# A change to a kernel

A Trainium2 kernel in raw Bass. Each change is traced through the code before it is run; then its result is given, and at the end why.

## The inputs

From the reference program:

~~~python
D_MODEL = 1024
BATCH = 1
SEQ = 128
DEPTH = 2
DEC_BATCH = 1
DEC_SEQ = 512
PAST_LEN = 128
GRID_W = 64
ROPE_BASE = 10000.0
NORM_EPS = 1e-6
NEG_INF = -1e30
QBLOCK = 128
N_BRANCH = 4
BRANCH_W = 256
RET_H = 4
RET_DK = 64
RET_DV = 64
RET_CHUNK = 128
WIN_HQ = 4
WIN_HKV = 2
WIN_HD = 64
WINDOW = 128
WIN_BLOCK = 128
DIFF_H = 4
DIFF_D = 32
DIFF_DV = 2 * DIFF_D
MLA_H = 4
MLA_NOPE = 64
MLA_ROPE = 32
MLA_V = 64
MLA_QRANK = 256
MLA_KVRANK = 128
D_FF = 2816
CONV_W = 3
IN_SPLITS = (RET_H * RET_DK, RET_H * RET_DK, RET_H * RET_DV, RET_H * RET_DV, WIN_HQ * WIN_HD, WIN_HKV * WIN_HD, WIN_HKV * WIN_HD, DIFF_H * 2 * DIFF_D, DIFF_H * 2 * DIFF_D, DIFF_H * DIFF_DV, MLA_QRANK, MLA_KVRANK, MLA_ROPE)
IN_WIDTH = sum(IN_SPLITS)
kernel_name = 'hybrid_diffusion_step'
~~~

The reference program's inputs, by name, type and shape:

~~~text
x_prompt: float32 [1, 128, 1024]
x_sample: float32 [1, 512, 1024]
state_ret: float32 [1, 2, 2, 4, 64, 64]
cache_win_k: float32 [1, 2, 128, 2, 64]
cache_win_v: float32 [1, 2, 128, 2, 64]
cache_diff_k: float32 [1, 2, 128, 4, 64]
cache_diff_v: float32 [1, 2, 128, 4, 64]
cache_mla_ckv: float32 [1, 2, 128, 128]
cache_mla_krope: float32 [1, 2, 128, 32]
c: float32 [1, 1024]
c_ctx: float32 [1024]
w_mod: float32 [2, 1024, 6144]
b_mod: float32 [2, 6144]
g_mix: float32 [2, 1024]
w_in: float32 [2, 1024, 2720]
ret_decay: float32 [2, 2, 4]
win_sink: float32 [2, 4]
diff_lambda: float32 [2, 4, 32]
g_diff: float32 [2, 64]
g_mla_q: float32 [2, 256]
w_mla_uq: float32 [2, 256, 384]
g_mla_kv: float32 [2, 128]
w_mla_ukv: float32 [2, 128, 512]
w_branch: float32 [2, 4, 256, 1024]
w_gate: float32 [2, 1024, 4096]
b_gate: float32 [2, 4096]
w_out: float32 [2, 1024, 1024]
g_ffn: float32 [2, 1024]
w_up: float32 [2, 1024, 5632]
b_up: float32 [2, 5632]
w_conv: float32 [2, 3, 5632]
b_conv: float32 [2, 5632]
w_down: float32 [2, 2816, 1024]
g_final: float32 [1024]
~~~

## The kernel

This version passes the check below. Parts that the changes do not touch are left out, as marked.

~~~python
import math
from contextlib import ExitStack
import numpy as np
import concourse.bass as bass
from concourse import mybir
F32 = mybir.dt.float32
F32R = mybir.dt.float32r
ACT = mybir.ActivationFunctionType
ALU = mybir.AluOpType
AX = mybir.AxisListType
P = 128
D = 1024
KD = D // P
DEPTH = 2
CTX = 128
LAT = 512
TOK = CTX + LAT
T = TOK // P
NL = LAT // P
HALF = TOK // 2
PAST = 128
KEYS = TOK + PAST
# ... lines 23 to 26 left out
FFT = D_FF // P
# ... lines 28 to 30 left out
SCALES = {1: 64 ** -0.5, 2: 32 ** -0.5, 3: 96 ** -0.5}
BANK = 512
PADDED = TOK + 2
# ... lines 34 to 47 left out
def shape_constants():
# ... lines 49 to 53 left out
    row, col = i[:, None], i[None, :]
# ... lines 55 to 86 left out
UNITS = weight_units()
# ... lines 88 to 95 left out
HEADS = [(br, t, h) for br in (1, 2, 3) for t in range(T) for h in range(4)]
MAPS = []
for a, (br, t, h) in enumerate(HEADS):
    MAPS += [(a, c) for c in range(2 if br == 2 else 1)]
FIRST_MAP = [next(m for m, (b, _) in enumerate(MAPS) if b == a) for a in range(len(HEADS))]
N_MAPS, N_HEADS = len(MAPS), len(HEADS)
def window_blocks(t):
    if t == 0:
        return [(0, None)]
    near = [(b, "mprev" if b < t else "mnext" if b > t else None) for b in (t - 1, t, t + 1) if 1 <= b <= NL]
    return near + [(T, None)]
def key_blocks(br, t):
    if br == 1:
        return [b for b, _ in window_blocks(t)]
    return [0] if t == 0 else list(range(1, T + 1))
def build(nc, a, outs):
# ... lines 112 to 114 left out
    with ctx:
# ... lines 116 to 125 left out
        h_hi, h_lo = at("h_hi", [P, KD, TOK], F32R), at("h_lo", [P, KD, TOK], F32R)
# ... lines 127 to 146 left out
        sink = at("sink", [P, 4])
# ... lines 148 to 157 left out
        stat = at("stat", [P, 7, 8])
# ... lines 159 to 164 left out
        z5 = at("z5", [P, T, 160], offset=Z0)
        z_mq = at("z_mq", [P, T, 384], offset=Z1)
        v_mla = at("v_mla", [P, T + 1, BW], offset=Z0 + T * 160 * 4)
        rope_tmp = {1: at("rope1", [P, NL, 384], offset=TMP), 2: at("rope2", [P, NL, 512], offset=FM + 12288),
# ... lines 169 to 214 left out
        def c(name, lo=0, hi=None):
            s, n = where[name]
            return const[:, s + lo:s + (n if hi is None else hi)]
        ident = c("ident")
        ps = ctx.enter_context(nc.psum_tensor("ps", [P, 8 * BANK], F32))
        def state_of(r, n):
            return state0[:, r] if n == (0, NL - 1)[r] else states[:, r, n]
        def bank(b, lo=0, hi=BANK):
            return ps[:, b * BANK + lo:b * BANK + hi]
# ... lines 224 to 231 left out
        BMOD, GMIX, GFFN, BGATE, BUP, BCONV, WCONV = 0, 48, 56, 64, 96, 140, (184, 228, 272)
# ... lines 233 to 252 left out
        z_mm, z_done = Signal("in_product", 6 * T), Signal("z_ready", 6 * T)
        branch_loaded = [Signal(f"branch_loaded{i}", 32) for i in range(2)]
        cache_out = Signal("cache_written", 16 * 10)
# ... lines 256 to 265 left out
        rope_done = Signal("roped", 3)
        qk_mm, qk_done = Signal("qk_transposed", 7), Signal("qk_ready", 7)
        s_mm, bias_done, exp_done = Signal("scores", N_MAPS), Signal("softmax_bias", N_MAPS), Signal("exponents", N_MAPS)
# ... lines 269 to 271 left out
        prep_in, prep_act, prep_done = Signal("mla_sums"), Signal("mla_by_scalar", 2), Signal("mla_normed")
        MLA_ITEMS = 4 + T + 4 + (T + 1) + 4
        mla_mm, mla_done = Signal("mla_product", MLA_ITEMS), Signal("mla_ready", MLA_ITEMS)
# ... lines 275 to 284 left out
        vstep, vstart = Signal("vector_step"), Signal("vector_start")
        def counts(li):
            def now(sig, k):
                assert k > 0
                return li * sig.per + k
# ... lines 290 to 351 left out
        def unit_cols(u):
            _, k, n = unit_shape[u]
# ... lines 354 to 358 left out
        SPLITS = [u for u, unit in enumerate(UNITS) if unit[2]]
# ... lines 360 to 369 left out
        def parts_released(s):
            kind, i, _ = UNITS[SPLITS[s]]
# ... lines 372 to 381 left out
        def _(sp):
# ... lines 383 to 433 left out
            sp.dma_start(g_fin[:], a["g_final"].unsqueeze(0).to_broadcast([P, D])).then_inc(gfin.sem, 16)
# ... lines 435 to 440 left out
        def _(pool):
# ... lines 442 to 453 left out
        def _(pe):
            mm, tr = nc.tensor.matmul, nc.tensor.transpose
            pe.wait_ge(start_loaded.sem, 80)
            tr(bank(7, 0, 16), crow[:, :], ident[0:16, 0:16]).then_inc(cond_t.sem, 1)
            for k in range(KD):
# ... lines 459 to 464 left out
            pe.wait_ge(xin_done.sem, KD)
            pe.wait_ge(cond_done.sem, 3)
            pe.wait_ge(made.sem, 3)
            with pe.Fori(0, DEPTH) as li:
                now = counts(li)
                nxt = {"u": 0, "s": 0}
                def raw_unit(kind):
# ... lines 472 to 475 left out
                    _, k, n = unit_shape[u]
                    return raw[u % RAW][:, 0:k * n].rearrange("p (k n) -> p k n", k=k)
                def split_unit(kind):
# ... lines 479 to 483 left out
                    _, k, n = unit_shape[u]
                    return [w[s % WS][:, 0:k * n].rearrange("p (k n) -> p k n", k=k) for w in (w_hi, w_lo)]
                def product3(outs2, w_hl, w_at, x_hl, x_at, first, final):
                    for q, (wi, xi) in enumerate(((0, 0), (0, 1), (1, 0))):
                        for out, at_ in zip(outs2, x_at):
                            ins = mm(out, w_at(w_hl[wi]), at_(x_hl[xi]), start=first and q == 0, stop=final and q == 2)
                    return ins
                def mod_unit(i):
                    w_hl = split_unit("mod")
# ... lines 493 to 495 left out
                    for k in range(KD):
                        for q in range(2):
                            last = mm(ps[0:4, c0:c0 + 256], cond_r[:, k, :], w_hl[q][:, k, :],
                                      start=k == 0 and q == 0, stop=k == KD - 1 and q == 1)
                    last.then_inc(mod_mm.sem, 1)
                def mod_transpose(i):
# ... lines 502 to 504 left out
                    for m in range(2):
                        c0 = mod_t_col(i) + 2 * m
                        last = mm(ps[:, c0:c0 + 2], mod_row[0:4, i % 2, m * P:(m + 1) * P], c("fold")[0:4, :], start=True, stop=True)
                    last.then_inc(mod_t.sem, 1)
                def token_sums(i):
                    pe.wait_ge(ss_done[i].sem, now(ss_done[i], 1))
                    for t in range(T):
                        last = mm(bank(4, t, t + 1), ss[:, t * P:(t + 1) * P], ones[:, 0:1], start=True, stop=True)
                    last.then_inc(ss_mm.sem, 1)
                def spread_rstd(i):
                    pe.wait_ge(diag_done.sem, now(diag_done, i + 1))
                    for t in range(T):
                        last = mm(bank(6, t * P, t * P + P), ones[:], diag[:, t, :], start=True, stop=True)
                    last.then_inc(bc_mm.sem, 1)
                def in_product(g):
# ... lines 520 to 538 stand in the diff
                    for c2 in range(2):
                        for t in range(T):
                            last = tr(bank(2 * c2, t * P, t * P + P), o_tm[:, t, c2 * P:(c2 + 1) * P], ident)
                        last.then_inc(ot_mm.sem, 1)
                def attention(br):
                    head0 = 4 * T * (br - 1)
                    for i in range(STEPS):
                        if i < 4 * T:
                            a_ = head0 + i
                            _, t, h = HEADS[a_]
                            for m2 in range(2 if br == 2 else 1):
                                m = FIRST_MAP[a_] + m2
# ... lines 551 to 553 left out
                                for col, k0, n in score_runs(key_blocks(br, t)):
                                    last = mm(bank(b, col, col + n), query(br, t, h, m2), keys(br, h, m2, k0, n),
                                              start=True, stop=True)
                                last.then_inc(s_mm.sem, 1)
                        if 1 <= i <= 4 * T:
                            a_ = head0 + i - 1
                            m = FIRST_MAP[a_]
# ... lines 561 to 564 left out
                            if a_:
                                pe.wait_ge(pt_done.sem, now(pt_done, a_))
                            for j in range(len(key_blocks(br, HEADS[a_][1]))):
                                last = tr(bank(4, j * P, j * P + P), probs[:, m % 4, j * P:(j + 1) * P], ident)
                            last.then_inc(pt_mm.sem, 1)
                        if 2 <= i <= 4 * T + 1:
                            a_ = head0 + i - 2
                            _, t, h = HEADS[a_]
                            pe.wait_ge(pt_done.sem, now(pt_done, a_ + 1))
                            if h == 0 and a_:
# ... lines 575 to 578 left out
                            kb = key_blocks(br, t)
                            for j, b in enumerate(kb):
                                last = mm(bank(6, 64 * h, 64 * h + 64), probs_t[:, a_ % 2, j, :], values(br, b, h),
# ... lines 582 to 589 left out
                for s, (n, c0) in enumerate(((96, 0), (88, 96), (88, 184), (44, 272))):
# ... lines 591 to 603 left out
                for t in range(T):
                    pe.wait_ge(z_done.sem, now(z_done, t + 1))
                    if t >= 2:
                        pe.wait_ge(rt_done.sem, now(rt_done, t - 1))
                    else:
                        pe.wait_ge(z_done.sem, now(z_done, t + 3))
# ... lines 610 to 612 left out
                for t in range(T):
                    pe.wait_ge(kd_done.sem, now(kd_done, t + 1))
                    pe.wait_ge(z_done.sem, now(z_done, T + t + 1))
# ... lines 616 to 750 left out
                for mp in range(4):
                    wb = w_br[mp % 2]
                    for n in range(NB):
                        w_hl = split_unit("gate")
# ... lines 755 to 781 left out
                for mp in range(4):
                    w_hl = split_unit("out")
# ... lines 784 to 797 left out
                for g, (j0, nj) in enumerate(UP_GROUPS):
                    for j in range(j0, j0 + nj):
                        w_hl = split_unit("up")
# ... lines 801 to 816 left out
                    for mp in range(4):
                        w_hl = split_unit("down")
# ... lines 819 to 844 left out
        def _(sc):
# ... lines 846 to 851 left out
            with sc.Fori(0, DEPTH) as li:
# ... lines 853 to 870 left out
                def norm(i):
# ... lines 872 to 882 left out
                    for k in range(KD):
# ... lines 884 to 886 left out
                        for w, (c0, c1) in enumerate(((0, CTX), (CTX, TOK))):
                            ins = act_(hf[:, k % 2, c0:c1], t1[:, k % 2, c0:c1], ACT.Identity, bias=mod[:, 24 * i + k, w:w + 1],
# ... lines 889 to 891 left out
                        act_(h_hi[:, k, :], hf[:, k % 2, :], ACT.Copy).then_inc(hh_done.sem, 1)
                def take_z(g):
                    n, b0 = G_COLS[g][1], 5 if g in (1, 4) else 0
                    for t in range(T):
                        sc.wait_ge(z_mm.sem, now(z_mm, T * g + t + 1))
                        dst = z5[:, t, :] if g == 5 else z[{1: 1, 4: 1}.get(g, 0)][:, t, :]
                        act_(dst, bank((b0 + t) % 8, 0, n), ACT.Copy).then_inc(z_done.sem, 1)
                def store(dst, src):
                    sc.dma_start(dst, src).then_inc(cache_out.sem, 16)
# ... lines 901 to 904 left out
                def attention(br):
                    head0 = 4 * T * (br - 1)
                    for i in range(STEPS):
                        if i < 4 * T:
                            a_ = head0 + i
                            _, t, h = HEADS[a_]
                            nk = P * len(key_blocks(br, t))
                            for m2 in range(2 if br == 2 else 1):
                                m = FIRST_MAP[a_] + m2
                                sc.wait_ge(bias_done.sem, now(bias_done, m + 1))
                                if m >= 4:
                                    sc.wait_ge(pt_mm.sem, now(pt_mm, MAPS[m - 4][0] + 1))
                                bias = stat[:, 1, m % 8:m % 8 + 1]
                                if br == 1:
                                    act_(stat[:, 3, m % 8:m % 8 + 1], sink[:, h:h + 1], ACT.Exp, bias=bias)
                                act_(probs[:, m % 4, 0:nk], bank(2 * (m % 2), 0, nk), ACT.Exp, bias=bias, scale=SCALES[br],
                                     accum_out=stat[:, 2, m % 8:m % 8 + 1]).then_inc(exp_done.sem, 1)
                        if 1 <= i <= 4 * T:
                            a_ = head0 + i - 1
                            nk = P * len(key_blocks(br, HEADS[a_][1]))
                            sc.wait_ge(pt_mm.sem, now(pt_mm, a_ + 1))
                            if a_ >= 2:
                                sc.wait_ge(pv_mm.sem, now(pv_mm, a_ - 1))
                            act_(probs_t[:, a_ % 2].rearrange("p b q -> p (b q)")[:, 0:nk], bank(4, 0, nk), ACT.Copy)\
# ... lines 929 to 972 left out
                sc.wait_ge(z_done.sem, now(z_done, 3 * T))
# ... lines 974 to 976 left out
                round_unit()
                take_o(0)
                for r in range(3):
                    sc.wait_ge(qk_mm.sem, now(qk_mm, r + 1))
                    if r == 2:
                        for half_ in range(2):
                            for g in range(2):
                                ins = act_(wk_t[64 * half_:64 * half_ + 64, g, :], ps[64 * g:64 * g + 64, 0:KEYS], ACT.Copy)
                        ins.then_inc(qk_done.sem, 1)
                    else:
                        act_(wq_t[:, r, :], bank(4 + 2 * r, 0, TOK), ACT.Copy).then_inc(qk_done.sem, 1)
                sc.wait_ge(cache_out.sem, now(cache_out, 16 * 4))
                attention(1)
                sc.wait_ge(cache_out.sem, now(cache_out, 16 * 6))
                round_unit()
                take_z(3)
                round_unit()
                sc.wait_ge(z_done.sem, now(z_done, 4 * T))
                store(o_diff_k[0, one].rearrange("l p h d -> p (l h d)"), z[0][:, 0, 256:512])
                take_z(4)
                sc.wait_ge(z_done.sem, now(z_done, 5 * T))
                store(o_diff_v[0, one].rearrange("l p h d -> p (l h d)"), z[1][:, 0, 0:256])
                round_unit()
                round_unit()
                take_o(1)
# ... lines 1002 to 1008 left out
                sc.wait_ge(cache_out.sem, now(cache_out, 16 * 8))
                take_z(5)
                round_unit()
                sc.wait_ge(z_done.sem, now(z_done, 6 * T))
# ... lines 1013 to 1017 left out
                act_(sq_kv[:], z5[:, :, 0:128], ACT.Square).then_inc(prep_act.sem, 1)
# ... lines 1019 to 1022 left out
                sc.wait_ge(prep_done.sem, now(prep_done, 1))
                store(o_ckv[0, one].rearrange("l p d -> p (l d)"), z5[:, 0, 0:128])
                store(o_krope[0, one].rearrange("l p d -> p (l d)"), z5[:, 0, 128:160])
                k = 0
                def take(dst, rows_, n, src=None):
# ... lines 1028 to 1030 left out
                    act_(dst, ps[0:rows_, b * BANK:b * BANK + n] if src is None else src(b), ACT.Copy).then_inc(mla_done.sem, 1)
# ... lines 1032 to 1035 left out
                take(mk_t[64:96, :, :], 32, KEYS, lambda b: ps[0:32, b * BANK:b * BANK + KEYS].unsqueeze(1).to_broadcast([32, 4, KEYS]))
                for t in range(T):
                    take(z_mq[:, t, :], P, 384)
# ... lines 1039 to 1073 left out
                for g, (j0, nj) in enumerate(UP_GROUPS):
                    for j in range(j0, j0 + nj):
# ... lines 1076 to 1079 left out
                        for part in range(2):
                            bias = vcol[:, BUP + FFT * part + j:BUP + FFT * part + j + 1]
                            u = u_pad[:, j % 2, part, :]
                            for d0, b, c0, n in ((1, 0, 0, CTX), (2 + CTX, 0, CTX, HALF - CTX), (2 + HALF, 1, 0, HALF)):
                                ins = act_(u[:, d0:d0 + n], bank(s4 + 2 * part + b, c0, c0 + n), ACT.Identity, bias=bias)
                        ins.then_inc(up_done.sem, 1)
# ... lines 1086 to 1091 left out
                        if j >= ACT_SLOTS:
                            before = next(g_ for g_, (a0, n_) in enumerate(UP_GROUPS) if a0 <= j - ACT_SLOTS < a0 + n_)
# ... lines 1094 to 1099 left out
                sc.wait_ge(cache_out.sem, now(cache_out, 16 * 10))
# ... lines 1101 to 1103 left out
            sc.wait_ge(cache_out.sem, DEPTH * cache_out.per)
        @block.vector
        def _(ve):
            V = nc.vector
            tt, ts, stt = V.tensor_tensor, V.tensor_scalar, V.scalar_tensor_tensor
            V.memset(ones[:], 1.0).then_inc(made.sem, 1)
            V.memset(eps_c[:], EPS).then_inc(made.sem, 1)
            V.memset(lam_init[:], LAM0).then_inc(made.sem, 1)
            ve.wait_ge(made.sem, 3)
            ve.wait_ge(cond_t.sem, 1)
            V.tensor_copy(cond[:], bank(7, 0, 16)).then_inc(cond_raw.sem, 1)
            ve.wait_ge(cond_sig.sem, 1)
            ve.wait_ge(cond_raw.sem, 1)
            tt(cond[:], cond[:], stat[:, 0:2, :].rearrange("p a b -> p (a b)"), ALU.mult).then_inc(cond_done.sem, 1)
            ve.wait_ge(cond_done.sem, 1)
            cond_k = cond[:].rearrange("p (w k) -> p k w", w=2)
            V.tensor_copy(cond_r[:, :, 0:2], cond_k).then_inc(cond_done.sem, 1)
            ve.wait_ge(cond_done.sem, 2)
            tt(cond_r[:, :, 2:4], cond_k, cond_r[:, :, 0:2].bitcast(F32), ALU.subtract).then_inc(cond_done.sem, 1)
            base = ve.alloc_register("vector_base")
            ve.reg_mov(base, 0)
            for k in range(KD):
# ... lines 1126 to 1130 left out
                if k:
                    tt(ss[:], ss[:], sq[:], ALU.add).then_inc((vstart if k < KD - 1 else ss_done[0]).sem, 1)
            with ve.Fori(0, DEPTH) as li:
                now = counts(li)
                step = Steps(ve.snap(base))
                def take_mod(i):
                    ve.wait_ge(mod_t.sem, now(mod_t, i + 1))
                    c0 = mod_t_col(i)
                    tt(mod[:, 2 * i:2 * i + 2, :], ps[:, c0:c0 + 4].rearrange("p (m w) -> p m w", m=2),
                       vcol[:, BMOD + 2 * i:BMOD + 2 * i + 2].unsqueeze(2).to_broadcast([P, 2, 2]), ALU.add).then_inc(mod_done.sem, 1)
# ... lines 1141 to 1145 left out
                def scale(i):
                    g0 = (GMIX, GFFN)[i]
                    stt(scl[:, i], mod[:, 24 * i + 8:24 * i + 16, :], 1.0, vcol[:, g0:g0 + 8].unsqueeze(2).to_broadcast([P, 8, 2]),
                        ALU.add, ALU.mult).then_inc(scl_done.sem, 1)
                def rstd(i):
                    ve.wait_ge(rms_done.sem, now(rms_done, i + 1))
                    V.reciprocal(st5[:, 1, 0:T], st5[:, 0, 0:T]).then_inc(vstep.sem, 1)
                    ve.wait_ge(vstep.sem, step())
                    tt(diag[:], ident.unsqueeze(1).to_broadcast([P, T, P]), st5[:, 1, 0:T].unsqueeze(2).to_broadcast([P, T, P]), ALU.mult)\
                        .then_inc(diag_done.sem, 1)
                def norm(i):
                    ve.wait_ge(bc_mm.sem, now(bc_mm, i + 1))
                    for k in range(KD + 1):
                        if k < KD:
                            if k >= 2:
                                ve.wait_ge(hf_done.sem, now(hf_done, 8 * i + k - 1))
                            tt(t1[:, k % 2, :], x[:, k, :], bank(6, 0, TOK), ALU.mult).then_inc(t1_done.sem, 1)
                        if k:
# ... lines 1164 to 1184 stand in the diff
                            m = FIRST_MAP[a_]
                            ve.wait_ge(exp_done.sem, now(exp_done, m + 2))
                            c0, p0, p1 = m % 8, m % 4, (m + 1) % 4
                            V.reciprocal(stat[:, 4, c0:c0 + 1], stat[:, 2, c0 + 1:c0 + 2]).then_inc(vstep.sem, 1)
                            V.tensor_copy(dden[:, (a_ // 4) % 2, a_ % 4:a_ % 4 + 1], stat[:, 2, c0:c0 + 1])
                            ve.wait_ge(vstep.sem, step())
                            stt(stat[:, 5, c0:c0 + 1], stat[:, 4, c0:c0 + 1], lam[:], stat[:, 2, c0:c0 + 1], ALU.mult, ALU.mult).then_inc(vstep.sem, 1)
# ... lines 1192 to 1221 stand in the diff
                            ve.wait_ge(pv_mm.sem, now(pv_mm, a_ + 4))
                            if t == 0:
                                ve.wait_ge(ot_mm.sem, now(ot_mm, 2 * br))
                            src = bank(6, 0, BW)
                            if br == 2:
                                den = dden[:, (a_ // 4) % 2, :]
                                ve.wait_ge(comb_done.sem, now(comb_done, 4 * t + 4))
                            else:
                                c0 = FIRST_MAP[a_] % 8
                                ve.wait_ge(exp_done.sem, now(exp_done, FIRST_MAP[a_] + 4))
                                den = stat[:, 2, c0:c0 + 4]
                                if br == 1:
                                    tt(stat[:, 4, c0:c0 + 4], den, stat[:, 3, c0:c0 + 4], ALU.add).then_inc(vstep.sem, 1)
                                    ve.wait_ge(vstep.sem, step())
                                    den = stat[:, 4, c0:c0 + 4]
                            V.reciprocal(orec[:], den).then_inc(vstep.sem, 1)
                            ve.wait_ge(vstep.sem, step())
                            tt(o_tm[:, t, :].rearrange("p (h d) -> p h d", h=4), src.rearrange("p (h d) -> p h d", h=4),
                               orec[:].unsqueeze(2).to_broadcast([P, 4, 64]), ALU.mult).then_inc(oev_done.sem, 1)
# ... lines 1241 to 1245 left out
                wide20 = lambda ap: ap.unsqueeze(2).to_broadcast([P, 20, 64])
                ve.wait_ge(vec_t.sem, now(vec_t, 1))
                V.tensor_copy(vcol[:], bank(0, 0, 316)).then_inc(vec_done.sem, 1)
                ve.wait_ge(vec_done.sem, now(vec_done, 1))
                ve.wait_ge(small.sem, now(small, 16 * N_SMALL))
                for odd in range(2):
                    half_ = slice(64 * odd, 64 * odd + 64)
                    V.tensor_copy(decay[half_, 8:12], decay[half_, 0:8].rearrange("p (c e) -> p e c", e=2)[:, odd]).then_inc(vstep.sem, 1)
# ... lines 1254 to 1258 left out
                V.tensor_reduce(dsum[:, 0:2], dprod[:], AX.X, ALU.add).then_inc(tab_arg.sem, 1)
# ... lines 1260 to 1270 left out
                ts(s2, zc, 2.0, None, ALU.add).then_inc(vstep.sem, 1)
                ve.wait_ge(vstep.sem, step())
                V.reciprocal(q_, s2).then_inc(vstep.sem, 1)
# ... lines 1274 to 1278 left out
                ts(q_, s2, 1.0 / 19, None, ALU.mult).then_inc(vstep.sem, 1)
                ve.wait_ge(vstep.sem, step())
                for n in (17, 15, 13, 11, 9, 7, 5, 3):
                    stt(q_, q_, 1.0 / n, s2, ALU.add, ALU.mult).then_inc(vstep.sem, 1)
                    ve.wait_ge(vstep.sem, step())
                stt(q_, q_, 1.0, s_, ALU.add, ALU.mult).then_inc(vstep.sem, 1)
                ve.wait_ge(vstep.sem, step())
                ts(s_, decay[:], 0.0, None, ALU.min).then_inc(vstep.sem, 1)
                ve.wait_ge(vstep.sem, step())
                stt(lgam[:], q_, -2.0, s_, ALU.mult, ALU.add).then_inc(tab_arg.sem, 1)
                stt(lam[:], dsum[:, 2:3], -1.0, dsum[:, 3:4], ALU.mult, ALU.add).then_inc(vstep.sem, 1)
# ... lines 1290 to 1292 left out
                ts(one_minus[:], lam_init[:], -1.0, 1.0, ALU.mult, ALU.add).then_inc(vstep.sem, 1)
                ve.wait_ge(vstep.sem, step())
                ts(gd[:], g_diff[:], one_minus[:], None, ALU.mult).then_inc(vstep.sem, 1)
# ... lines 1296 to 1298 left out
                stt(decay_f[:], decay_f[:], K8, c("upf").unsqueeze(1).to_broadcast([P, 4, P]), ALU.mult, ALU.mult)
                stt(decay_b[:], decay_b[:], K8, c("upb").unsqueeze(1).to_broadcast([P, 4, P]), ALU.mult, ALU.mult).then_inc(vstep.sem, 1)
                ve.wait_ge(vstep.sem, step())
                tt(dmask[:], decay_f[:], decay_b[:], ALU.add).then_inc(vstep.sem, 1)
                ve.wait_ge(vstep.sem, step())
                ts(kdec[:], kdec[:], K8, None, ALU.mult).then_inc(vstep.sem, 1)
                ve.wait_ge(vstep.sem, step())
                for t in range(T):
                    ve.wait_ge(z_done.sem, now(z_done, t + 1))
                    if t >= 2:
                        ve.wait_ge(u_mm.sem, now(u_mm, t - 1))
                    tt(kd[:, t % 2].rearrange("p (r h) d -> p r h d", r=2),
                       z[0][:, t, 256:512].rearrange("p (h d) -> p h d", h=4).unsqueeze(1).to_broadcast([P, 2, 4, 64]),
                       kdec[:].unsqueeze(3).to_broadcast([P, 2, 4, 64]), ALU.mult).then_inc(kd_done.sem, 1)
                u_at = lambda t, r: bank(4 + t // 2, 256 * (t % 2) + 128 * r, 256 * (t % 2) + 128 * r + 128).rearrange("p (j d) -> p j d", j=2)
                ve.wait_ge(u_mm.sem, now(u_mm, T))
                V.tensor_copy(state_c[:].rearrange("p c d -> p (c d)"), bank(4, 0, 256)).then_inc(st_out.sem, 1)
                for r in range(2):
                    for n in (range(1, NL) if r == 0 else range(NL - 2, -1, -1)):
                        before, t = (n - 1, n) if r == 0 else (n + 1, n + 2)
                        for j in range(2):
                            ins = stt(states[:, r, n, j, :], state_of(r, before)[:, j, :], cdec[:, 2 * r + j:2 * r + j + 1],
                                      u_at(t, r)[:, j, :], ALU.mult, ALU.add)
                        if r == 1 and n == 0:
                            ins.then_inc(s_done.sem, 1)
                        else:
                            ins.then_inc(vstep.sem, 1)
                            ve.wait_ge(vstep.sem, step())
                for t in range(T):
# ... lines 1328 to 1334 left out
                    tt(q_dec[:, t % 2].rearrange("p (r j) n -> p r j n", r=2), rqk[:, 0:2, t * P:(t + 1) * P].unsqueeze(1).to_broadcast([P, 2, 2, P]),
                       qdec[:].rearrange("p (r j) n -> p r j n", r=2), ALU.mult).then_inc(rst_done.sem, 1)
                ve.wait_ge(ro_done.sem, now(ro_done, T))
                V.tensor_reduce(st5[:, 0, :], heads(o_tm[:]), AX.X, ALU.add).then_inc(vstep.sem, 1)
                ve.wait_ge(vstep.sem, step())
                ts(st5[:, 1, :], st5[:, 0, :], 1.0 / 64, None, ALU.mult).then_inc(vstep.sem, 1)
                ve.wait_ge(vstep.sem, step())
                tt(heads(post[:]), heads(o_tm[:]), wide20(st5[:, 1, :]), ALU.subtract).then_inc(post_in.sem, 1)
                ve.wait_ge(post_act.sem, now(post_act, 1))
                V.tensor_reduce(st5[:, 2, :], heads(o_tm[:]), AX.X, ALU.add).then_inc(post_in.sem, 1)
                ve.wait_ge(post_act.sem, now(post_act, 2))
                V.reciprocal(st5[:, 0, :], st5[:, 3, :]).then_inc(vstep.sem, 1)
                ve.wait_ge(vstep.sem, step())
                tt(heads(post[:]), heads(post[:]), wide20(st5[:, 0, :]), ALU.mult).then_inc(vstep.sem, 1)
                ve.wait_ge(vstep.sem, step())
                tt(post[:], post[:], z[1][:, :, 256:512], ALU.mult).then_inc(vstep.sem, 1)
# ... lines 1351 to 1365 stand in the diff
                ve.wait_ge(post_act.sem, now(post_act, 4))
                V.tensor_reduce(st5[:, 2, :], heads(post[:]), AX.X, ALU.add).then_inc(post_in.sem, 1)
                ve.wait_ge(post_act.sem, now(post_act, 5))
                V.reciprocal(st5[:, 0, :], st5[:, 3, :]).then_inc(vstep.sem, 1)
                ve.wait_ge(vstep.sem, step())
                tt(heads(o_tm[:]), heads(o_tm[:]), wide20(st5[:, 0, :]), ALU.mult).then_inc(vstep.sem, 1)
                ve.wait_ge(vstep.sem, step())
                tt(heads(o_tm[:]), heads(o_tm[:]), gd[:].unsqueeze(1).to_broadcast([P, 20, 64]), ALU.mult).then_inc(diff_o.sem, 1)
                ve.wait_ge(z_done.sem, now(z_done, 6 * T))
                ve.wait_ge(prep_act.sem, now(prep_act, 1))
                V.tensor_reduce(st5[:, 0, 0:T], post[:], AX.X, ALU.add)
                V.tensor_reduce(st5[:, 0, T:2 * T], sq_kv[:], AX.X, ALU.add).then_inc(prep_in.sem, 1)
                ve.wait_ge(prep_act.sem, now(prep_act, 2))
                V.reciprocal(st5[:, 0, 0:2 * T], st5[:, 1, 0:2 * T]).then_inc(vstep.sem, 1)
                ve.wait_ge(vstep.sem, step())
                zq, zk = z[1][:, :, 256:512], z5[:, :, 0:128]
                tt(zq, zq, st5[:, 0, 0:T].unsqueeze(2).to_broadcast([P, T, BW]), ALU.mult).then_inc(vstep.sem, 1)
                ve.wait_ge(vstep.sem, step())
                tt(zq, zq, g_mq[:].unsqueeze(1).to_broadcast([P, T, BW]), ALU.mult).then_inc(vstep.sem, 1)
                ve.wait_ge(vstep.sem, step())
                tt(zk, zk, st5[:, 0, T:2 * T].unsqueeze(2).to_broadcast([P, T, P]), ALU.mult).then_inc(vstep.sem, 1)
# ... lines 1387 to 1395 stand in the diff
                ve.wait_ge(mod_done.sem, now(mod_done, 24))
                scale(1)
                ve.wait_ge(oev_done.sem, now(oev_done, 3 * T))
                for mp in range(4):
                    for n in range(NB):
                        for m in range(2):
                            i = 8 * mp + 2 * n + m
                            ve.wait_ge(gate_sig.sem, now(gate_sig, i + 1))
# ... lines 1404 to 1407 left out
                            if n:
                                ve.wait_ge(gate_read.sem, now(gate_read, i + 1))
                                ins = tt(acc[:, m, :], acc[:, m, :], gprod[:], ALU.add)
                                if n == NB - 1:
                                    ins.then_inc(mix_acc.sem, 1)
                                    ve.wait_ge(mix_acc.sem, now(mix_acc, 2 * mp + m + 1))
                                else:
                                    ins.then_inc(vstep.sem, 1)
# ... lines 1416 to 1420 left out
                def add_square(m):
                    tt((sq if m else ss)[:], x[:, m, :], x[:, m, :], ALU.mult).then_inc(vstep.sem, 1)
                    ve.wait_ge(vstep.sem, step())
                    return tt(ss[:], ss[:], sq[:], ALU.add) if m else None
                def add_to_x(k, gate0, pieces):
                    for w, c0, src in pieces:
                        n = src.shape[1]
                        ins = stt(x[:, k, c0:c0 + n], src, mod[:, gate0 + k, w:w + 1], x[:, k, c0:c0 + n], ALU.mult, ALU.add)
                    return ins
                for m in range(KD):
# ... lines 1431 to 1435 left out
                    ins = add_square(m)
                    if m == KD - 1:
                        ins.then_inc(ss_done[1].sem, 1)
                    elif m:
                        ins.then_inc(vstep.sem, 1)
# ... lines 1441 to 1444 left out
                for col, n in ((0, 1), (1 + CTX, 1), (UB - 2, 2)):
                    ins = V.memset(u_pad[:, :, :, col:col + n], 0.0)
                ins.then_inc(pads_done.sem, 1)
                for g, (j0, nj) in enumerate(UP_GROUPS):
                    for j in range(j0, j0 + nj):
                        ve.wait_ge(up_done.sem, now(up_done, j + 1))
                        for part in range(2):
                            col = lambda b0: vcol[:, b0 + FFT * part + j:b0 + FFT * part + j + 1]
                            u, cv = u_pad[:, j % 2, part, :], conv[:, part, :]
                            ts(cv, u[:, 0:PADDED], col(WCONV[0]), col(BCONV), ALU.mult, ALU.add).then_inc(vstep.sem, 1)
                            ve.wait_ge(vstep.sem, step())
                            stt(cv, u[:, 1:1 + PADDED], col(WCONV[1]), cv, ALU.mult, ALU.add).then_inc(vstep.sem, 1)
                            ve.wait_ge(vstep.sem, step())
                            ins = stt(cv, u[:, 2:2 + PADDED], col(WCONV[2]), cv, ALU.mult, ALU.add)
                            if part == 0:
                                ins.then_inc(vstep.sem, 1)
                                ve.wait_ge(vstep.sem, step())
                        ins.then_inc(cv_done.sem, 1)
# ... lines 1463 to 1469 left out
                    for m in range(8):
# ... lines 1471 to 1474 left out
                        if g == len(UP_GROUPS) - 1:
                            ve.wait_ge(x_down.sem, now(x_down, 8 * g + m + 1))
                            ins = add_square(m)
                            if m == KD - 1:
                                ins.then_inc(ss_done[0].sem, 1)
                            elif m:
                                ins.then_inc(vstep.sem, 1)
                                ve.wait_ge(vstep.sem, step())
                ts(lam_init[:], lam_init[:], LAM_DECAY, 0.8 * (1 - LAM_DECAY), ALU.mult, ALU.add).then_inc(vstep.sem, 1)
# ... lines 1484 to 1487 left out
            V.reciprocal(st5[:, 1, 0:T], st5[:, 3, 0:T]).then_inc(yrec.sem, 1)
# ... lines 1489 to 1509 left out
~~~

## The check

Each version is built for the chip and then run in the instruction-level simulator with its race detector on. The run must end, and the outputs must be finite and agree with the reference within bounds. A version can fail by a data race, a semaphore race, a deadlock, NaN or inf, wrong values, a read of memory that it has not written, or a refusal by the build. The simulator fills memory that was never written with NaN and refuses most reads of bytes that still belong to an earlier tile.

## Change 1, to the kernel above

~~~diff
--- before.py
+++ after.py
@@ -520,19 +520,20 @@
                     n, base = G_COLS[g][1], 5 if g in (1, 4) else 0
                     for half in range(2):
                         w_hl = split_unit("in")
-                        for k4 in range(4):
+                        steps = [(k4, t) for k4 in range(4) for t in range(T)] if half == 0 else \
+                            [(k4, t) for t in range(T) for k4 in range(4)]
+                        for k4, t in steps:
                             k = 4 * half + k4
-                            if g == 0:
+                            if g == 0 and t == 0:
                                 pe.wait_ge(h_done.sem, now(h_done, k + 1))
-                            for t in range(T):
-                                b = (base + t) % 8
-                                if k == 0 and g in (1, 4) and b < 2:
-                                    pe.wait_ge(z_done.sem, now(z_done, T * (g - 1) + b + 1))
-                                for q, (xi, wi) in enumerate(((0, 0), (0, 1), (1, 0))):
-                                    last = mm(bank(b, 0, n), (h_hi, h_lo)[xi][:, k, t * P:(t + 1) * P], w_hl[wi][:, k4, :],
-                                              start=k == 0 and q == 0, stop=k == KD - 1 and q == 2)
-                                if k == KD - 1:
-                                    last.then_inc(z_mm.sem, 1)
+                            b = (base + t) % 8
+                            if k == 0 and g in (1, 4) and b < 2:
+                                pe.wait_ge(z_done.sem, now(z_done, T * (g - 1) + b + 1))
+                            for q, (xi, wi) in enumerate(((0, 0), (0, 1), (1, 0))):
+                                last = mm(bank(b, 0, n), (h_hi, h_lo)[xi][:, k, t * P:(t + 1) * P], w_hl[wi][:, k4, :],
+                                          start=k == 0 and q == 0, stop=k == KD - 1 and q == 2)
+                            if k == KD - 1:
+                                last.then_inc(z_mm.sem, 1)
                         if half == 0:
                             last.then_inc(half_mm.sem, 1)
                 def o_transposes(br):
@@ -1164,21 +1165,48 @@
                             q = k - 1
                             ve.wait_ge(hh_done.sem, now(hh_done, 8 * i + q + 1))
                             tt(h_lo[:, q, :], hf[:, q % 2, :], h_hi[:, q, :].bitcast(F32), ALU.subtract).then_inc(h_done.sem, 1)
-                def rope(zv, n, w, cos, sin, tmp):
+                def rope(zv, n, w, cos, sin, tmp, ready):
                     cosv = cos.rearrange("p (t c) -> p t c", t=NL)
                     sinv = sin.rearrange("p (t c) -> p t c", t=NL)
-                    for i in range(4):
-                        lo, other = i * w, (i ^ 1) * w
-                        ins = tt(tmp[:, :, :, lo:lo + w], zv[:, :, :, other:other + w],
-                                 sinv[:, :, lo:lo + w].unsqueeze(2).to_broadcast([P, NL, n, w]), ALU.mult)
-                    ins.then_inc(vstep.sem, 1)
-                    ve.wait_ge(vstep.sem, step())
-                    tt(zv, zv, cosv.unsqueeze(2).to_broadcast([P, NL, n, 4 * w]), ALU.mult).then_inc(vstep.sem, 1)
-                    ve.wait_ge(vstep.sem, step())
-                    return tt(zv, zv, tmp, ALU.add)
+                    for t in range(NL):
+                        ready(t + 1)
+                        for i in range(4):
+                            lo, other = i * w, (i ^ 1) * w
+                            ins = tt(tmp[:, t, :, lo:lo + w], zv[:, t, :, other:other + w],
+                                     sinv[:, t, lo:lo + w].unsqueeze(1).to_broadcast([P, n, w]), ALU.mult)
+                        ins.then_inc(vstep.sem, 1)
+                        ve.wait_ge(vstep.sem, step())
+                        tt(zv[:, t], zv[:, t], cosv[:, t].unsqueeze(1).to_broadcast([P, n, 4 * w]), ALU.mult).then_inc(vstep.sem, 1)
+                        ve.wait_ge(vstep.sem, step())
+                        ins = tt(zv[:, t], zv[:, t], tmp[:, t], ALU.add)
+                    return ins
                 def attention(br):
                     head0 = 4 * T * (br - 1)
+                    def softmax_bias(a_, m2):
+                        _, t, h = HEADS[a_]
+                        nk = P * len(key_blocks(br, t))
+                        m = FIRST_MAP[a_] + m2
+                        ve.wait_ge(s_mm.sem, now(s_mm, m + 1))
+                        b = 2 * (m % 2)
+                        if br == 1:
+                            masked = [(j, mk) for j, (_, mk) in enumerate(window_blocks(t)) if mk]
+                            for j, mk in masked:
+                                ins = tt(bank(b, j * P, j * P + P), bank(b, j * P, j * P + P), c(mk), ALU.add)
+                            if masked:
+                                ins.then_inc(vstep.sem, 1)
+                                ve.wait_ge(vstep.sem, step())
+                        col = slice(m % 8, m % 8 + 1)
+                        V.tensor_reduce(stat[:, 0, col], bank(b, 0, nk), AX.X, ALU.max).then_inc(vstep.sem, 1)
+                        ve.wait_ge(vstep.sem, step())
+                        if br == 1:
+                            ts(stat[:, 0, col], stat[:, 0, col], SCALES[br], sink[:, h:h + 1], ALU.mult, ALU.max).then_inc(vstep.sem, 1)
+                            ve.wait_ge(vstep.sem, step())
+                            ts(stat[:, 1, col], stat[:, 0, col], -1.0, None, ALU.mult).then_inc(bias_done.sem, 1)
+                        else:
+                            ts(stat[:, 1, col], stat[:, 0, col], -SCALES[br], None, ALU.mult).then_inc(bias_done.sem, 1)
                     for i in range(STEPS):
+                        if i < 4 * T:
+                            softmax_bias(head0 + i, 0)
                         if br == 2 and 1 <= i <= 4 * T:
                             a_ = head0 + i - 1
                             nk = P * len(key_blocks(br, HEADS[a_][1]))
@@ -1192,30 +1220,8 @@
                             ve.wait_ge(vstep.sem, step())
                             stt(probs[:, p0, 0:nk], probs[:, p1, 0:nk], stat[:, 5, c0:c0 + 1], probs[:, p0, 0:nk], ALU.mult, ALU.add)\
                                 .then_inc(comb_done.sem, 1)
-                        if i < 4 * T:
-                            a_ = head0 + i
-                            _, t, h = HEADS[a_]
-                            nk = P * len(key_blocks(br, t))
-                            for m2 in range(2 if br == 2 else 1):
-                                m = FIRST_MAP[a_] + m2
-                                ve.wait_ge(s_mm.sem, now(s_mm, m + 1))
-                                b = 2 * (m % 2)
-                                if br == 1:
-                                    masked = [(j, mk) for j, (_, mk) in enumerate(window_blocks(t)) if mk]
-                                    for j, mk in masked:
-                                        ins = tt(bank(b, j * P, j * P + P), bank(b, j * P, j * P + P), c(mk), ALU.add)
-                                    if masked:
-                                        ins.then_inc(vstep.sem, 1)
-                                        ve.wait_ge(vstep.sem, step())
-                                col = slice(m % 8, m % 8 + 1)
-                                V.tensor_reduce(stat[:, 0, col], bank(b, 0, nk), AX.X, ALU.max).then_inc(vstep.sem, 1)
-                                ve.wait_ge(vstep.sem, step())
-                                if br == 1:
-                                    ts(stat[:, 0, col], stat[:, 0, col], SCALES[br], sink[:, h:h + 1], ALU.mult, ALU.max).then_inc(vstep.sem, 1)
-                                    ve.wait_ge(vstep.sem, step())
-                                    ts(stat[:, 1, col], stat[:, 0, col], -1.0, None, ALU.mult).then_inc(bias_done.sem, 1)
-                                else:
-                                    ts(stat[:, 1, col], stat[:, 0, col], -SCALES[br], None, ALU.mult).then_inc(bias_done.sem, 1)
+                        if br == 2 and i < 4 * T:
+                            softmax_bias(head0 + i, 1)
                         if i >= 6 and (i - 3) % 4 == 3:
                             t = (i - 3) // 4
                             a_ = head0 + 4 * t
@@ -1351,15 +1357,14 @@
                 ve.wait_ge(vstep.sem, step())
                 ve.wait_ge(post_act.sem, now(post_act, 3))
                 tt(o_tm[:], post[:], o_tm[:], ALU.mult).then_inc(ret_o.sem, 1)
-                ve.wait_ge(z_done.sem, now(z_done, 3 * T))
                 ve.wait_ge(ret_o.sem, now(ret_o, 1))
-                ve.wait_ge(cache_out.sem, now(cache_out, 16 * 6))
                 rope(z[0][:, 1:T, 0:384].rearrange("p t (n c) -> p t n c", c=64), 6, 16, c("c16"), c("s16"),
-                     rope_tmp[1][:].rearrange("p t (n c) -> p t n c", c=64)).then_inc(rope_done.sem, 1)
+                     rope_tmp[1][:].rearrange("p t (n c) -> p t n c", c=64),
+                     lambda t: ve.wait_ge(z_done.sem, now(z_done, 2 * T + t + 1))).then_inc(rope_done.sem, 1)
                 attention(1)
-                ve.wait_ge(z_done.sem, now(z_done, 4 * T))
                 rope(z[0][:, 1:T, :].rearrange("p t (n c) -> p t n c", c=32), 16, 8, c("c8"), c("s8"),
-                     rope_tmp[2][:].rearrange("p t (n c) -> p t n c", c=32)).then_inc(rope_done.sem, 1)
+                     rope_tmp[2][:].rearrange("p t (n c) -> p t n c", c=32),
+                     lambda t: ve.wait_ge(z_done.sem, now(z_done, 3 * T + t + 1))).then_inc(rope_done.sem, 1)
                 attention(2)
                 ve.wait_ge(oev_done.sem, now(oev_done, 2 * T))
                 V.tensor_copy(stat[:, 6, 0:1], stat[:, 4, 0:1]).then_inc(post_in.sem, 1)
@@ -1387,9 +1392,10 @@
                 ve.wait_ge(vstep.sem, step())
                 tt(zk, zk, g_mkv[:].unsqueeze(1).to_broadcast([P, T, P]), ALU.mult).then_inc(vstep.sem, 1)
                 ve.wait_ge(vstep.sem, step())
-                rope(z5[:, 1:T, 128:160].unsqueeze(2), 1, 8, c("c8"), c("s8"), rope_tmp[4][:]).then_inc(prep_done.sem, 1)
-                ve.wait_ge(mla_done.sem, now(mla_done, 4 + T))
-                rope(z_mq[:, 1:T, :].rearrange("p t (h c) -> p t h c", h=4)[:, :, :, 64:96], 4, 8, c("c8"), c("s8"), rope_tmp[3][:])\
+                rope(z5[:, 1:T, 128:160].unsqueeze(2), 1, 8, c("c8"), c("s8"), rope_tmp[4][:],
+                     lambda t: None).then_inc(prep_done.sem, 1)
+                rope(z_mq[:, 1:T, :].rearrange("p t (h c) -> p t h c", h=4)[:, :, :, 64:96], 4, 8, c("c8"), c("s8"), rope_tmp[3][:],
+                     lambda t: ve.wait_ge(mla_done.sem, now(mla_done, 4 + t + 1)))\
                     .then_inc(rope_done.sem, 1)
                 attention(3)
                 take_mod(23)
~~~

### Trace

1. Hunks, in order.
- `in_product`: half 0 keeps k4 outer and t inner; half 1 becomes t outer and k4 inner. Touches banks `(base + t) % 8`, `h_done`, `z_mm`, `half_mm`.
- `rope`: works per tile and gains a `ready` callback. Touches z, tmp, `vstep`.
- `attention` on Vector: the bias code becomes `softmax_bias`; for branch 2 the combine of head i-1 moves between the two maps of head i. Touches `stat`, `probs`, banks 0 to 3, `bias_done`, `comb_done`.
- Callers of ropes 1 and 2: the whole-group waits `3 * T` and `4 * T` become per-tile waits, and `cache_out` 16*6 goes away.
- MLA ropes: the wait `4 + T` becomes `4 + t + 1`.

2. `in_product`, half 0. Pairs run (0,0)..(0,4),(1,0)..(3,4), as before. `if g == 0 and t == 0` waits for `h_done` k+1 = 1,2,3,4 before the first tile of each k. The guard for `g in (1, 4) and b < 2` fires at k=0: base 5 with t=3 gives b=0, waiting for T*(g-1)+1; t=4 gives b=1, waiting for +2. Neither changes. `half_mm` hangs on (3,4), the last matmul of the half.

3. Half 1. Pairs run (0,0),(1,0),(2,0),(3,0),(0,1)... up to (3,4). At t=0 the waits are `h_done` 5,6,7,8, all before t=1, so every later read of `h_hi`/`h_lo` is covered. Per bank, k still runs 4..7, with start only at k=0, q=0 and stop at k=7, q=2. Each bank is its own accumulation, so running t outermost cannot clear another one's bits. `z_mm` rises at (3,0),(3,1)..(3,4): five increments in tile order, as `T * g + t + 1` expects.

4. Does an early `z_mm` expose a bank or the weights? Scalar may read bank t while TensorE writes bank t+1. With base 0 the banks are 0,1,2,3,4; with base 5 they are 5,6,7,0,1. All five are distinct, and no bank is revisited within the half. The Trainium skill's PSUM page puts the collision at bank and quadrant, so these do not meet. The weights are read until (3,4), whose increment is the fifth. `parts_released` is partly left out; in the old order, too, the first four increments came before the last weight read, so a correct release had to use the fifth.

5. Could the half-1 wait for `h_done` 8 at t=0 close a cycle? Vector's `norm` waits for `bc_mm`, `hf_done` and `hh_done`; the first is issued before the products and the rest come from Scalar. The printed chain has no product in it.

6. `rope` shapes. For branch 1, zv is [P,4,6,64]; zv[:, t] is [P,6,64]; tmp[:, t, :, lo:lo+16] is [P,6,16]; `sinv[:, t, lo:lo + w].unsqueeze(1)` broadcasts to [P,6,16]. Branch 2 has n=16, w=8: [P,16,8]. For z5, zv is [P,4,1,32] with slice [P,1,32]. For z_mq, [P,4,4,32] gives [P,4,32]. All operands are SBUF fp32 starting at partition 0, legal for Vector.

7. `rope` ordering. Trip t=0: four products into tmp[:,0], the last increments `vstep`, wait; multiply, increment, wait; add, with no increment. Trip t=1 uses other rows of zv and tmp, so the outstanding add meets nothing. At t=3 the returned add carries `rope_done` or `prep_done`. Vector is a strict FIFO, so the three earlier adds are covered by that last signal. `step()` is called once per increment: eight per rope instead of two, in issue order.

8. Tile indices in the callback. `ready(t + 1)` passes 1,2,3,4, while zv starts at tile 1. Rope 1 waits for 2T+2=12, 13, 14, 15. `take_z(2)` brings tile j to 2T+j+1, so tile 1 is 12 and tile 4 is 15=3T. Rope 2 waits for 17..20, where tile 4 is 4T. Only Scalar's in-order copies increment `z_done`.

9. MLA q rope. The takes of `z_mq` follow the `mk_t` take; the old threshold 4+T for all five tiles puts tile t at 4+t+1, giving 6,7,8,9. k-rope needs no callback, since it comes after the earlier `z_done` 6T wait. Tmp 3 is now written while TensorE may still form later q tiles. Its offset is in a line left out, so overlap with those operands cannot be judged.

10. Removed `cache_out` 16*6. Which DMA source could rope 1 overwrite? It writes z[0][:,1:T] and `rope1` at TMP, 4*384*4 = 6144 bytes. The printed stores from z read tile 0 only, bytes 0..2047 of the row, while tile 1 starts at 2048. `state_c` is another apparent source, and its address is not printed. Scalar keeps `16 * 4` before `attention(1)`, so its exponents, and Vector evacuations that wait for them, remain ordered after the first four stores. It keeps `16 * 6` before `take_z(3)`, which overwrites tile 0. Rope 2 reaches its first write only through z_done 17, after that wait. Only rope 1's tmp against an early store lacks a printed line, and no printed line shows an overlap.

11. Branch 2 attention order. Map m=20+2i belongs to head i. Step 0: bias 20, bias 21. Step 1: bias 22, combine maps 20/21, bias 23. Step 19: bias 58, combine 56/57, bias 59; step 20: combine 58/59 only. Does bias(i,0) before the combine deadlock? TensorE issues the scores of step i before its transposes of head i-1, which need the combine. The scores reuse the bank of map m-2, whose exponent depends on a bias already issued; the exact guard is left out. Scalar's exponent m waits for the transposes of head i-2, needing combine i-2, issued a step earlier. Combine i-1 needs exponents of maps through 2i-1 of the branch, whose biases precede. No cycle appears.

12. Columns. At step 1, bias 22 writes stat rows 0 and 1, column 6; the combine uses rows 2, 4 and 5 at columns 4 and 5. Row 1 of column 6 was last read by exponent 14, long finished. `softmax_bias` writes no `probs`. Evacuation still waits for `comb_done` 4t+4, and the combine of that head still comes earlier in the stream. Branches 1 and 3 have one map each and keep their old order.

13. Weighing. Accumulation order, tile thresholds, rope completion and the new combine order all close on printed lines. The riskiest new access is rope 1's write at TMP without the cache wait; its z part closes by `z[0][:, 1:T, ...]` against tile 0, its tmp part rests on an unseen layout, as does tmp 3. No printed line yields a fault, so a pass is the forecast, with a data race the main alternative.

Verdict before the run: it passes the check (chance of passing: 75 in 100).

### Result

The version failed with a semaphore race.

~~~text
SemaphoreRace: Activation (I-16309) waits for semaphore $139 cache_written >= 64, which can be met by Activation (I-10726) (incremented it to 16), Activation (I-10731) (incremented it to 32), Activation (I-10736) (incremented it to 48), Activation (I-10741) (incremented it to 64) and also by Activation (I-10736) (incremented it to 48), Activation (I-10741) (incremented it to 64), Activation (I-10788) (incremented it to 80), Activation (I-10789) (incremented it to 96): on hardware the wait may pass after either.
~~~

## Trying a fix

The message concerns Scalar's printed `now(cache_out, 16 * 4)` wait: its 64 can come from stores 10726 to 10741, or from completions including 10788 and 10789, stores five and six. Those two likely sit in lines 974 to 976, before that wait, and nothing orders their increments after the first four. Previously Vector waited for 96 before rope 1; `rope_done`, and likely the transposes, carried that order to Scalar through `qk_mm`. The deleted `16 * 6` wait removed it. Scalar must collect 64 before issuing store five. Raising its late wait to 96 would count correctly, but leave `wq_t` and `wk_t` writes unordered against early stores. Vector also needs 64 before writing `rope1`, whose overlap with a store source is unprinted; restoring 96 there would hold rope 1 behind `3 * T`. The other printed cache waits precede the next stores.

~~~diff
--- before.py
+++ after.py
@@ -972,4 +972,5 @@
                 act_(o_tm[:], z[1][:, :, 256:512], ACT.Sigmoid).then_inc(post_act.sem, 1)
                 take_z(2)
+                sc.wait_ge(cache_out.sem, now(cache_out, 16 * 4))
                 sc.wait_ge(z_done.sem, now(z_done, 3 * T))
                 store(o_win_k[0, one].rearrange("l p h d -> p (l h d)"), z[0][:, 0, 256:384])
@@ -987,5 +988,4 @@
                     else:
                         act_(wq_t[:, r, :], bank(4 + 2 * r, 0, TOK), ACT.Copy).then_inc(qk_done.sem, 1)
-                sc.wait_ge(cache_out.sem, now(cache_out, 16 * 4))
                 attention(1)
                 sc.wait_ge(cache_out.sem, now(cache_out, 16 * 6))
@@ -1359,4 +1359,5 @@
                 tt(o_tm[:], post[:], o_tm[:], ALU.mult).then_inc(ret_o.sem, 1)
                 ve.wait_ge(ret_o.sem, now(ret_o, 1))
+                ve.wait_ge(cache_out.sem, now(cache_out, 16 * 4))
                 rope(z[0][:, 1:T, 0:384].rearrange("p t (n c) -> p t n c", c=64), 6, 16, c("c16"), c("s16"),
                      rope_tmp[1][:].rearrange("p t (n c) -> p t n c", c=64),
~~~

Scalar now issues stores five and six after collecting 64, so their increments follow all four counted ones, for Scalar's wait and for Vector's. Neither wait needs rope 1, so no cycle is added, and the per-tile `ready` waits remain. The placement rests on left-out stores lying after the `3 * T` wait. A race at the unprinted tmp 3 layout or another hidden order could still surface; the closed count outweighs these. Chance of passing: 75 in 100.

The patched version passed the check.

The pass bears out the count. The context of the patch prints one later store, that of `o_win_k`, after the moved wait; that the other one lies there too is inferred from the pass. The version was not run on a chip. The patch cures the race with more order than needed. "Scalar must collect 64" and "Vector also needs 64" overstate: waiting for 96 would count correctly, and no printed line shows the `rope1` overlap. It gives up overlap of the first four stores with later stores and rope 1.

## Why change 1 failed

By the Trainium skill's DMA page, DMAs in flight on one semaphore raise it in parts and in no fixed order, so a partial count names no stores. Vector's `16 * 6` wait had protected the count: all six stores were complete before rope 1, and Scalar's wait came after rope 1 by way of `qk_mm`. The link from `rope_done` to `qk_mm` is in left-out lines and is inferred.

On a chip the wait can pass with one of the first four stores unfinished, as that page states. Whether bytes are then spoiled depends on what the wait guards, which is not printed.

The trace in hindsight. Step 10 went wrong. It took the removed `cache_out` wait as a question of overlapping bytes only, and claimed "Scalar keeps `16 * 4` before `attention(1)`, so its exponents" stay after the first four stores. It assumed that 64 means the first four, without counting the stores in flight. Its sentence that only rope 1's tmp lacks a printed line is false for the same reason. Step 13 carries the miss on: it names rope 1's write as the riskiest point and a data race as the main alternative, and leaves the semaphore count out.

The printed code points to that count. Scalar waits for `16 * 4`, runs `attention(1)`, then waits for `16 * 6`, and the printed parts of `attention` hold no `store`. That suggests that two more stores precede the first wait; lines of `attention` are left out, and it is the message that settles it.

The worry in step 10 about rope 1's tmp stays open. The patched version makes Vector wait for the first four stores before rope 1, so its pass does not show whether those bytes overlap.

To carry over. When a wait on a semaphore shared by several DMAs is removed from one engine, count the DMAs issued before every remaining wait on it, on other engines too. A threshold below that total needs another chain, which orders the uncounted increments after the wait or after the counted ones, or which puts a wait for the full total before this wait, as the removed wait did.
